# Rework of the first projection phase: PSUM tags split in two, output staging tiles re-homed, tensor-engine warm-up and early loads, pacing constant

A Trainium2 kernel in Tile, reviewed for correctness before it was run.

## The reference

~~~python
import math
import jax, jax.numpy as jnp
from jax import lax
import numpy as np
D_MODEL = 2048
BATCH = 1
SEQ = 512
DEPTH = 1
DEC_BATCH = 1
DEC_SEQ = 1024
PAST_LEN = 128
HEAD_DIM = 64
N_HEADS_A = 16
N_KV_HEADS_A = 4
GROUP_A = N_HEADS_A // N_KV_HEADS_A
WINDOW = 128
BLOCK = 128
N_HEADS_B = 8
D_A = N_HEADS_A * HEAD_DIM
D_KV_A = N_KV_HEADS_A * HEAD_DIM
D_B = N_HEADS_B * 2 * HEAD_DIM
D_MIX = D_A + D_B
SPLIT_WIDTHS = [D_A, D_KV_A, D_KV_A, D_A, D_B, D_B, D_B, D_B]
D_IN_PROJ = sum(SPLIT_WIDTHS)
SPLIT_POINTS = [int(c) for c in np.cumsum(SPLIT_WIDTHS)[:-1]]
NUM_BUCKETS = 32
MAX_DISTANCE = 128
EPS = 1e-6
kernel_name = "hymba_swa_sink_diffattn_t5bias_encoder"
def rms_norm(x, g):
    xf = x.astype(jnp.float32)
    y = xf * lax.rsqrt(jnp.mean(xf * xf, axis=-1, keepdims=True) + EPS)
    return (y * g.astype(jnp.float32)).astype(x.dtype)
def t5_bucket(rel):
    half = NUM_BUCKETS // 2
    max_exact = half // 2
    bucket = jnp.where(rel > 0, half, 0)
    n = jnp.abs(rel)
    nf = jnp.maximum(n, 1).astype(jnp.float32)
    large = max_exact + (jnp.log(nf / max_exact) / math.log(MAX_DISTANCE / max_exact)
                         * (half - max_exact)).astype(jnp.int32)
    large = jnp.minimum(large, half - 1)
    return bucket + jnp.where(n < max_exact, n, large)
def window_gqa(q, k, v, sink, rel_bias_a):
    B, S = q.shape[0], q.shape[1]
    nb = S // BLOCK
    qb = q.reshape(B, nb, BLOCK, N_KV_HEADS_A, GROUP_A, HEAD_DIM)
    pad = ((0, 0), (BLOCK, BLOCK), (0, 0), (0, 0))
    kp = jnp.pad(k, pad).reshape(B, nb + 2, BLOCK, N_KV_HEADS_A, HEAD_DIM)
    vp = jnp.pad(v, pad).reshape(B, nb + 2, BLOCK, N_KV_HEADS_A, HEAD_DIM)
    kb = jnp.concatenate([kp[:, :-2], kp[:, 1:-1], kp[:, 2:]], axis=2)
    vb = jnp.concatenate([vp[:, :-2], vp[:, 1:-1], vp[:, 2:]], axis=2)
    s = jnp.einsum('bnqhgd,bnkhd->bnhgqk', qb, kb).astype(jnp.float32) * (HEAD_DIM ** -0.5)
    qi = jnp.arange(BLOCK)[:, None]
    kj = jnp.arange(3 * BLOCK)[None, :]
    rel = kj - BLOCK - qi
    bias = rel_bias_a[t5_bucket(rel)].astype(jnp.float32)
    bias = bias.transpose(2, 0, 1).reshape(N_KV_HEADS_A, GROUP_A, BLOCK, 3 * BLOCK)
    kpos = jnp.arange(nb)[:, None] * BLOCK - BLOCK + kj
    valid = ((jnp.abs(rel) <= WINDOW)[None]
             & ((kpos >= 0) & (kpos < S))[:, None, :])
    s = jnp.where(valid[None, :, None, None], s + bias, -jnp.inf)
    sink_l = jnp.broadcast_to(sink.astype(jnp.float32).reshape(1, 1, N_KV_HEADS_A, GROUP_A, 1, 1),
                              s.shape[:-1] + (1,))
    p = jax.nn.softmax(jnp.concatenate([s, sink_l], axis=-1), axis=-1)[..., :-1]
    o = jnp.einsum('bnhgqk,bnkhd->bnqhgd', p.astype(v.dtype), vb)
    return o.reshape(B, S, D_A)
def diff_attention(q, k, v, lam, lam_init, subln_g, rel_bias_b):
    B, S = q.shape[0], q.shape[1]
    nb = S // BLOCK
    qb = q.reshape(B, nb, BLOCK, N_HEADS_B, 2, HEAD_DIM).transpose(1, 0, 2, 3, 4, 5)
    kpos = jnp.arange(S)
    scale = HEAD_DIM ** -0.5
    def one_block(args):
        qblk, n = args
        s = jnp.einsum('bqhcd,bkhcd->bhcqk', qblk, k).astype(jnp.float32) * scale
        qpos = n * BLOCK + jnp.arange(BLOCK)
        rel = kpos[None, :] - qpos[:, None]
        bias = rel_bias_b[t5_bucket(rel)].astype(jnp.float32).transpose(2, 0, 1)
        p = jax.nn.softmax(s + bias[None, :, None], axis=-1)
        pd = p[:, :, 0] - lam * p[:, :, 1]
        return jnp.einsum('bhqk,bkhe->bqhe', pd.astype(v.dtype), v)
    o = lax.map(one_block, (qb, jnp.arange(nb)))
    o = o.transpose(1, 0, 2, 3, 4).reshape(B, S, N_HEADS_B, 2 * HEAD_DIM)
    o = rms_norm(o, subln_g) * (1.0 - lam_init)
    return o.reshape(B, S, D_B)
def mixer_layer(x, layer_idx, norm_g, w_in, w_out, sink, lq1, lk1, lq2, lk2, subln_g, rel_bias):
    B, S, _ = x.shape
    h = rms_norm(x, norm_g) @ w_in
    qa, ka, va, ga, qb, kb, vb, gb = jnp.split(h, SPLIT_POINTS, axis=-1)
    oa = window_gqa(qa.reshape(B, S, N_HEADS_A, HEAD_DIM),
                    ka.reshape(B, S, N_KV_HEADS_A, HEAD_DIM),
                    va.reshape(B, S, N_KV_HEADS_A, HEAD_DIM),
                    sink, rel_bias[:, :N_HEADS_A])
    lam_init = 0.8 - 0.6 * math.exp(-0.3 * layer_idx)
    lam = (jnp.exp(jnp.sum(lq1.astype(jnp.float32) * lk1.astype(jnp.float32)))
           - jnp.exp(jnp.sum(lq2.astype(jnp.float32) * lk2.astype(jnp.float32))) + lam_init)
    ob = diff_attention(qb.reshape(B, S, N_HEADS_B, 2, HEAD_DIM),
                        kb.reshape(B, S, N_HEADS_B, 2, HEAD_DIM),
                        vb.reshape(B, S, N_HEADS_B, 2 * HEAD_DIM),
                        lam, lam_init, subln_g, rel_bias[:, N_HEADS_A:])
    mixed = jnp.concatenate([jax.nn.silu(ga) * oa, jax.nn.silu(gb) * ob], axis=-1)
    return x + mixed @ w_out
def encode(x, norm_g, w_in, w_out, sink, lambda_q1, lambda_k1, lambda_q2, lambda_k2, subln_g,
           rel_bias, final_g):
    for l in range(DEPTH):
        x = mixer_layer(x, l, norm_g[l], w_in[l], w_out[l], sink[l], lambda_q1[l], lambda_k1[l],
                        lambda_q2[l], lambda_k2[l], subln_g[l], rel_bias)
    return rms_norm(x, final_g)
def setup_inputs(seed: int = 0) -> dict:
    key = jax.random.key(seed)
    ks = jax.random.split(key, 13)
    f32 = jnp.float32
    return {
        "x_prompt": jax.random.normal(ks[0], (BATCH, SEQ, D_MODEL), f32),
        "x_sample": jax.random.normal(ks[1], (DEC_BATCH, DEC_SEQ, D_MODEL), f32),
        "norm_g": 1.0 + 0.05 * jax.random.normal(ks[2], (DEPTH, D_MODEL), f32),
        "w_in": jax.random.normal(ks[3], (DEPTH, D_MODEL, D_IN_PROJ), f32) * D_MODEL ** -0.5,
        "w_out": jax.random.normal(ks[4], (DEPTH, D_MIX, D_MODEL), f32) * D_MIX ** -0.5,
        "sink": 0.5 * jax.random.normal(ks[5], (DEPTH, N_HEADS_A), f32),
        "lambda_q1": 0.1 * jax.random.normal(ks[6], (DEPTH, HEAD_DIM), f32),
        "lambda_k1": 0.1 * jax.random.normal(ks[7], (DEPTH, HEAD_DIM), f32),
        "lambda_q2": 0.1 * jax.random.normal(ks[8], (DEPTH, HEAD_DIM), f32),
        "lambda_k2": 0.1 * jax.random.normal(ks[9], (DEPTH, HEAD_DIM), f32),
        "subln_g": 1.0 + 0.05 * jax.random.normal(ks[10], (DEPTH, 2 * HEAD_DIM), f32),
        "rel_bias": 0.1 * jax.random.normal(ks[11], (NUM_BUCKETS, N_HEADS_A + N_HEADS_B), f32),
        "final_g": 1.0 + 0.05 * jax.random.normal(ks[12], (D_MODEL,), f32),
    }
def reference(x_prompt, x_sample, norm_g, w_in, w_out, sink, lambda_q1, lambda_k1, lambda_q2,
              lambda_k2, subln_g, rel_bias, final_g):
    y_prompt = encode(x_prompt, norm_g, w_in, w_out, sink, lambda_q1, lambda_k1, lambda_q2,
                      lambda_k2, subln_g, rel_bias, final_g)
    y_sample = encode(x_sample, norm_g, w_in, w_out, sink, lambda_q1, lambda_k1, lambda_q2,
                      lambda_k2, subln_g, rel_bias, final_g)
    return (y_prompt, y_sample)
_drawn_inputs = setup_inputs
def setup_inputs(seed=0):
    import zlib
    import numpy as np
    out = dict(_drawn_inputs(seed))
    spreads = {}
    factors = {'sink': 8.0, 'lambda_q1': 6.483, 'lambda_k2': 8.0, 'subln_g': 3.083}
    for name, (base, spread) in spreads.items():
        noise = np.random.default_rng([zlib.crc32(name.encode()), seed]).standard_normal(out[name].shape)
        drawn = base * np.exp(spread * noise) if base else spread * noise
        out[name] = __import__('jax').numpy.asarray(drawn.astype(out[name].dtype))
    for name, factor in factors.items():
        out[name] = (out[name] * factor).astype(out[name].dtype)
    return out
~~~

## The kernel before

This version passed the check below.

~~~python
import math
from contextlib import ExitStack
import concourse.bass as bass
import concourse.tile as tile
from concourse import mybir
from concourse.masks import make_identity
from concourse._compat import with_exitstack
F32 = mybir.dt.float32
F32R = mybir.dt.float32r
AF = mybir.ActivationFunctionType
ALU = mybir.AluOpType
PSUM = bass.MemoryType.PSUM
DRAM = bass.MemoryType.DRAM
P = 128
DM = 2048
KT = DM // P
TC = 512
HB = 8
NKV = 4
GRP = 4
DH = 64
EPS = 1e-6
LAM_INIT = 0.8 - 0.6 * math.exp(-0.3 * 0)
MASKED = -1.0e30
C_QB, C_KB, C_QA, C_KA, C_GA, C_GB = 0, 8, 16, 24, 26, 34
N_FM = 42
LB = 2048
LA = 512
LATE = 4
GAP_AS = 2.1
GAP_BS = 1.05
GAP_AP = 1.7
GAP_BP = 1.3
def raw(ap):
    return ap.bitcast(F32)
@with_exitstack
def kernel_body(
    ctx: ExitStack,
    tc: tile.TileContext,
    xt_p: bass.AP,
    xt_s: bass.AP,
    norm_g: bass.AP,
    w_fm: bass.AP,
    w_v: bass.AP,
    w_o: bass.AP,
    sink: bass.AP,
    lq1: bass.AP,
    lk1: bass.AP,
    lq2: bass.AP,
    lk2: bass.AP,
    subln_g: bass.AP,
    rel_bias: bass.AP,
    final_g: bass.AP,
    oh_a: bass.AP,
    oh_b: bass.AP,
    yt_p: bass.AP,
    yt_s: bass.AP,
):
    nc = tc.nc
    V, S, T = nc.vector, nc.scalar, nc.tensor
    dma = nc.sync.dma_start
    pdma = nc.gpsimd.dma_start
    const = ctx.enter_context(tc.tile_pool(name="const", bufs=1))
    dram = ctx.enter_context(tc.tile_pool(name="dram", bufs=1, space=DRAM))
    ident = const.tile([P, P], F32, name="ident")
    make_identity(nc, ident)
    ones = const.tile([P, P], F32, name="ones")
    nc.gpsimd.memset(ones, 1.0)
    mhalf = const.tile([P, HB], F32, name="mhalf")
    nc.gpsimd.memset(mhalf, -0.5)
    eps = const.tile([P, 1], F32, name="eps")
    nc.gpsimd.memset(eps, EPS)
    ng = const.tile([P, KT], F32, name="ng")
    dma(out=ng, in_=norm_g)
    fg = const.tile([P, KT], F32, name="fg")
    sg = const.tile([P, 1], F32, name="sg")
    nsink = const.tile([P, 4 * NKV], F32, name="nsink")
    nlam = const.tile([P, 1], F32, name="nlam")
    lsum = const.tile([P, 2], F32, name="lsum")
    def constants():
        dma(out=fg, in_=final_g)
        dma(out=sg, in_=subln_g)
        V.tensor_scalar(out=sg, in0=sg, scalar1=0.5 * (1.0 - LAM_INIT), scalar2=None, op0=ALU.mult)
        dma(out=nsink, in_=sink.to_broadcast([P, 4 * NKV]))
        V.tensor_scalar(out=nsink, in0=nsink, scalar1=-1.0, scalar2=None, op0=ALU.mult)
        with tc.tile_pool(name="lam", bufs=1) as lp:
            lin = lp.tile([P, 4, DH], F32, name="lin")
            for n, src in enumerate((lq1, lk1, lq2, lk2)):
                dma(out=lin[:, n, :], in_=src.to_broadcast([P, DH]))
            lprod = lp.tile([P, DH], F32, name="lprod")
            for n in range(2):
                V.tensor_tensor_reduce(
                    out=lprod, in0=lin[:, 2 * n, :], in1=lin[:, 2 * n + 1, :], scale=1.0, scalar=0.0,
                    op0=ALU.mult, op1=ALU.add, accum_out=lsum[:, n:n + 1],
                )
        S.activation(out=lsum, in_=lsum, func=AF.Exp)
        V.tensor_tensor(out=nlam, in0=lsum[:, 1:2], in1=lsum[:, 0:1], op=ALU.subtract)
        V.tensor_scalar(out=nlam, in0=nlam, scalar1=LAM_INIT, scalar2=None, op0=ALU.subtract)
    rep_a = [dram.tile([P, LA], F32, name=f"rep_a{h}") for h in range(16)]
    rep_b = [dram.tile([P, LB], F32, name=f"rep_b{h}") for h in range(HB)]
    def bias_rows(psp, pool):
        constants()
        yield
        rb = const.tile([33, 24], F32, name="rb")
        nc.gpsimd.memset(rb[32:33], MASKED)
        dma(out=rb[0:32], in_=rel_bias)
        row_a = dram.tile([16, LA], F32, name="row_a")
        row_b = dram.tile([HB, LB], F32, name="row_b")
        for n in range(1 + LB // TC):
            oh = pool.tile([P, TC], F32, name="xr")
            dma(out=oh[0:33], in_=oh_a if n == 0 else oh_b[:, (n - 1) * TC:n * TC])
            m, heads = (16, rb[:, 0:16]) if n == 0 else (HB, rb[:, 16:24])
            ps = psp.tile([P, 512], F32, name="pp")
            T.matmul(ps[0:m, :], lhsT=heads, rhs=oh[0:33], start=True, stop=True)
            o = ev.tile([P, TC], F32, name="o", bufs=2)
            V.tensor_copy(o[0:m], ps[0:m, :])
            dma(out=row_a if n == 0 else row_b[:, (n - 1) * TC:n * TC], in_=o[0:m])
            yield
        for h in range(16):
            dma(out=rep_a[h], in_=row_a[h:h + 1, :].to_broadcast([P, LA]))
            yield
        for h in range(HB):
            dma(out=rep_b[h], in_=row_b[h:h + 1, :].to_broadcast([P, LB]))
            yield
    def toeplitz(rep, length, start, width):
        flat = rep.rearrange("a b -> (a b)")[P - 1:P - 1 + P * (length - 1)]
        return flat.rearrange("(p l) -> p l", l=length - 1)[:, start - P + 1:start - P + 1 + width]
    class Record:
        pass
    done = set()
    def make_batch(nm, xt, yt, ntok, normed):
        b = Record()
        b.nm, b.xt, b.yt, b.n, b.normed = nm, xt, yt, ntok, normed
        b.nch = ntok // TC
        b.nb = ntok // P
        b.fm = [dram.tile([P, ntok], F32, name=f"fm_{nm}{c}") for c in range(N_FM)]
        b.fml = [dram.tile([P, ntok], F32, name=f"fml_{nm}{c}") for c in range(C_GA)]
        b.v = [dram.tile([ntok, 2, 256], F32, name=f"v_{nm}{g}") for g in range(5)]
        b.mix = [[dram.tile([P, TC], F32, name=f"mix_{nm}{c}_{k}") for k in range(KT)] for c in range(b.nch)]
        return b
    bs = make_batch("s", xt_s, yt_s, 1024, False)
    bp_ = make_batch("p", xt_p, yt_p, 512, True)
    act = ctx.enter_context(tc.tile_pool(name="act", bufs=KT))
    ev = ctx.enter_context(tc.tile_pool(name="ev", bufs=2))
    nrm = ctx.enter_context(tc.tile_pool(name="nrm", bufs=1))
    def square(t, pool):
        sq = pool.tile([P, TC], F32, name="sq")
        S.activation(out=sq, in_=t, func=AF.Square)
        return sq
    def sum_squares(acc, t, first):
        if first:
            S.activation(out=acc, in_=t, func=AF.Square)
        else:
            V.tensor_tensor(out=acc, in0=acc, in1=square(t, ev), op=ALU.add)
    def rsqrt_mean(dst, src, n):
        S.activation(out=dst, in_=src, func=AF.Sqrt, scale=1.0 / n, bias=eps)
        V.reciprocal(out=dst, in_=dst)
    def rstd_cols(acc, psp):
        ps = psp.tile([P, 512], F32, name="pp")
        for t in range(TC // P):
            T.matmul(ps[:, t:t + 1], lhsT=acc[:, t * P:(t + 1) * P], rhs=ones[:, 0:1], start=True, stop=True)
        rc = nrm.tile([P, TC // P], F32, name="rc", bufs=3)
        rsqrt_mean(rc, ps[:, 0:TC // P], DM)
        return rc
    def rstd_rows(rc, psp, pool=None, **kw):
        ps = psp.tile([P, 512], F32, name="pp")
        for t in range(TC // P):
            T.matmul(ps[:, t * P:(t + 1) * P], lhsT=rc[:, t:t + 1].to_broadcast([P, P]), rhs=ident, start=True, stop=True)
        if pool is None:
            return ps
        rb = pool.tile([P, TC], F32, name="rb", **kw)
        V.tensor_copy(rb, ps)
        return rb
    def fetch(b, c, k, pool):
        xr = pool.tile([P, TC], F32, name="xr")
        dma(out=xr, in_=b.xt[k * P:(k + 1) * P, c * TC:(c + 1) * TC])
        return xr
    def new_chunk():
        ch = Record()
        ch.hi, ch.lo = [], []
        return ch
    def split_x(ch, xr, k, pool, scale=None):
        hi = pool.tile([P, TC], F32R, name="hi")
        lo = pool.tile([P, TC], F32R, name="lo")
        if scale is None:
            S.copy(out=hi, in_=xr)
            V.tensor_tensor(out=lo, in0=xr, in1=raw(hi), op=ALU.subtract)
        else:
            S.activation(out=hi, in_=xr, func=AF.Copy, scale=scale)
            V.scalar_tensor_tensor(out=lo, in0=xr, scalar=scale, in1=raw(hi), op0=ALU.mult, op1=ALU.subtract)
        ch.hi.append(hi)
        ch.lo.append(lo)
    def load_mix(b, c, pool):
        ch = new_chunk()
        yield ch
        for k in range(KT):
            hi = pool.tile([P, TC], F32R, name="hi")
            lo = pool.tile([P, TC], F32R, name="lo")
            dma(out=raw(lo), in_=b.mix[c][k])
            S.copy(out=hi, in_=raw(lo))
            V.tensor_tensor(out=lo, in0=raw(lo), in1=raw(hi), op=ALU.subtract)
            ch.hi.append(hi)
            ch.lo.append(lo)
            yield
    class Weights:
        def __init__(self, wp, order, loads, splits):
            self.wp, self.todo, self.loads, self.splits = wp, order, loads, splits
            self.raw, self.ready = [], []
        def load(self):
            while self.todo and len(self.raw) < self.loads:
                wr = self.wp.tile([P, 512], F32, name="wr", bufs=self.loads)
                src = self.todo.pop(0)
                dma(out=wr.rearrange("p (a c) -> p a c", a=src.shape[1]), in_=src)
                self.raw.append(wr)
        def split(self, n):
            while len(self.ready) < n and (self.raw or self.todo):
                self.load()
                wr = self.raw.pop(0)
                wh = self.wp.tile([P, 512], F32R, name="wh", bufs=self.splits)
                S.copy(out=wh, in_=wr)
                wl = self.wp.tile([P, 512], F32R, name="wl", bufs=self.splits)
                V.tensor_tensor(out=wl, in0=wr, in1=raw(wh), op=ALU.subtract)
                self.ready.append((wh, wl))
                self.load()
        def next(self, a, before=None):
            self.load()
            if before:
                before()
            self.split(self.splits)
            wh, wl = self.ready.pop(0)
            return tuple(t.rearrange("p (a c) -> p a c", a=a) for t in (wh, wl))
    def tiles_v():
        return [w_v[g][:, 2 * part:2 * part + 2, :] for g in range(5) for part in range(8)]
    def tiles_p(w, cs):
        return [w[c][:, 4 * part:4 * part + 4, :] for c in cs for part in range(4)]
    def project(chs, psp, wp, along=iter(()), ahead=iter(())):
        ps = [psp.tile([P, 512], F32, name="pp") for _ in chs]
        for part in range(4):
            for _ in range(4):
                next(ahead, None)
            wh, wl = wp.next(4)
            for j in range(4):
                k = 4 * part + j
                for n, ch in enumerate(chs):
                    T.matmul(ps[n], lhsT=wh[:, j, :], rhs=ch.hi[k], start=(k == 0), stop=False)
                    T.matmul(ps[n], lhsT=wh[:, j, :], rhs=ch.lo[k], start=False, stop=False)
                for n, ch in enumerate(chs):
                    T.matmul(ps[n], lhsT=wl[:, j, :], rhs=ch.hi[k], start=False, stop=(k == KT - 1))
                if k >= 4 and k % 2 == 0:
                    next(along, None)
                yield len(chs) * 3 * 0.216
        return ps
    def in_fm(b, chs, c, psp, wp):
        ps = yield from project(chs, psp, wp)
        gate = c >= C_GA
        f = 0.125 if c < C_KB or C_QA <= c < C_KA else 1.0
        for n, ch in enumerate(chs):
            sl = slice(n * TC, (n + 1) * TC)
            o = ev.tile([P, TC], F32, name="o", bufs=2)
            th = ev.tile([P, TC], F32, name="sq", bufs=2)
            hi = th.bitcast(F32R)
            h = ps[n]
            if not b.normed:
                V.scalar_tensor_tensor(out=o, in0=h, scalar=f, in1=b.rb[n], op0=ALU.mult, op1=ALU.mult)
                h = o
            if gate:
                S.activation(out=th, in_=h, func=AF.Tanh, scale=0.5)
                V.scalar_tensor_tensor(out=o, in0=th, scalar=1.0, in1=h, op0=ALU.add, op1=ALU.mult)
                pdma(out=b.fm[c][:, sl], in_=o)
                continue
            if b.normed:
                S.activation(out=hi, in_=h, func=AF.Copy, scale=f)
                V.scalar_tensor_tensor(out=o, in0=h, scalar=f, in1=th, op0=ALU.mult, op1=ALU.subtract)
            else:
                S.copy(out=hi, in_=o)
                V.tensor_tensor(out=o, in0=o, in1=th, op=ALU.subtract)
            pdma(out=b.fm[c][:, sl], in_=th)
            pdma(out=b.fml[c][:, sl], in_=o)
        done.add((b.nm, "fm", c))
    def in_v(b, chs, g, psp, wp, before=None):
        ps = [[psp.tile([P, 2, 256], F32, name="pp") for _ in range(2)] for _ in chs]
        for part in range(8):
            wh, wl = wp.next(2, before and (lambda: before(g, part)))
            for j in range(2):
                k = 2 * part + j
                for n, ch in enumerate(chs):
                    for t in range(4):
                        o = ps[n][t // 2][:, t % 2, :]
                        tok = slice(t * P, (t + 1) * P)
                        T.matmul(o, lhsT=ch.hi[k][:, tok], rhs=wh[:, j, :], start=(k == 0 and t % 2 == 0), stop=False,
                                 skip_group_check=True)
                        T.matmul(o, lhsT=ch.hi[k][:, tok], rhs=wl[:, j, :], start=False, stop=False,
                                 skip_group_check=True)
                        T.matmul(o, lhsT=ch.lo[k][:, tok], rhs=wh[:, j, :], start=False, stop=(k == KT - 1),
                                 skip_group_check=True)
                yield len(chs) * 12 * 0.109
        if before:
            before(g, 8)
        for n, ch in enumerate(chs):
            for t in range(4):
                o = ev.tile([P, 2, 256], F32, name="ov", bufs=2)
                f = 1.0 if b.normed else b.rc[n][:, t:t + 1]
                h = ps[n][t // 2][:, t % 2, :]
                S.activation(out=o[:, 0, :].bitcast(F32R), in_=h, func=AF.Copy, scale=f)
                V.scalar_tensor_tensor(out=o[:, 1, :], in0=h, scalar=f, in1=o[:, 0, :], op0=ALU.mult, op1=ALU.subtract)
                tok = slice(n * TC + t * P, n * TC + (t + 1) * P)
                pdma(out=b.v[g][tok], in_=o)
        done.add((b.nm, "v", g))
    def in_v_all(b, chs, psp, wp, before=None):
        for g in range(5):
            yield from in_v(b, chs, g, psp, wp, before)
    order_fm = []
    for pr in range(2):
        order_fm += [C_KA + pr] + [C_QA + 4 * pr + j for j in range(4)] + [C_GA + 4 * pr + j for j in range(4)]
    for h in range(HB):
        order_fm += [C_KB + h, C_QB + h, C_GB + h]
    def in_fm_all(b, chs, psp, wp):
        for c in order_fm:
            yield from in_fm(b, chs, c, psp, wp)
    def out_proj(b, c, mix, psp, wp, yp, before):
        y = []
        ch = next(mix)
        acc = yp.tile([P, TC], F32, name="acc", bufs=1)
        for d in range(KT):
            xr = yp.tile([P, TC], F32, name="xr", bufs=2)
            dma(out=xr, in_=b.xt[d * P:(d + 1) * P, c * TC:(c + 1) * TC])
            ps = yield from project([ch], psp, wp, before, mix)
            y.append(yp.tile([P, TC], F32, name="y", bufs=KT))
            V.tensor_tensor(out=y[d], in0=ps[0], in1=xr, op=ALU.add)
            sum_squares(acc, y[d], d == 0)
        def finish(spread):
            rc = rstd_cols(acc, psp)
            yield
            r = rstd_rows(rc, psp, nrm if spread else None, bufs=2)
            for d in range(KT):
                yield
                V.scalar_tensor_tensor(out=y[d], in0=y[d], scalar=fg[:, d:d + 1], in1=r, op0=ALU.mult, op1=ALU.mult)
                pdma(out=b.yt[d * P:(d + 1) * P, c * TC:(c + 1) * TC], in_=y[d])
        return finish
    def need(*keys):
        for k in keys:
            while k not in done:
                yield None
    def attention_a(b, at, gap, pss, pst, pso, psp):
        n, nb = b.n, b.nb
        nv = 2 if b.normed else 1
        def load_head(kv):
            lo_rows = slice(DH, P) if kv % 2 == 0 else slice(0, DH)
            rows = slice(0, DH) if kv % 2 == 0 else slice(DH, P)
            feat = slice((kv % 2) * DH, (kv % 2 + 1) * DH)
            kk = at.tile([P, n], F32R, name="kk", bufs=nv)
            vv = at.tile([P, nb, P], F32R, name="vv", bufs=nv)
            for x, part, half, fm in ((0, slice(0, DH), rows, b.fm), (1, slice(DH, P), lo_rows, b.fml)):
                dma(out=raw(kk)[part], in_=fm[C_KA + kv // 2][feat, :])
                dma(out=raw(vv)[:, :, half], in_=b.v[0][:, x, kv * DH:(kv + 1) * DH].rearrange("(j p) d -> p j d", p=P))
            bias = at.tile([P, GRP, 384], F32, name="bias", bufs=nv)
            for g in range(GRP):
                dma(out=bias[:, g, :], in_=toeplitz(rep_a[kv * GRP + g], LA, 127, 384))
            return kk, bias, vv
        def load_q(kv, i):
            qq = at.tile([P, 2, GRP, P], F32R, name="qq", bufs=2)
            for g2 in range(2):
                for x, fm in enumerate((b.fm, b.fml)):
                    src = fm[C_QA + 2 * kv + g2][:, i * P:(i + 1) * P].rearrange("(g d) t -> d g t", d=DH)
                    dma(out=raw(qq)[0:DH, x, 2 * g2:2 * g2 + 2, :], in_=src)
                    dma(out=raw(qq)[DH:P, x, 2 * g2:2 * g2 + 2, :], in_=src)
            return qq
        def scores(u):
            kv, i, gp = u.at
            kk, bias, _ = u.head
            u.k0 = max(i - 1, 0)
            u.nk = (min(i + 1, nb - 1) - u.k0 + 1) * P
            nk, keys = u.nk, slice(u.k0 * P, u.k0 * P + u.nk)
            b0 = (u.k0 - i + 1) * P
            ns = nsink[:, kv * GRP + 2 * gp:kv * GRP + 2 * gp + 2]
            rows = slice(0, DH) if kv % 2 == 0 else slice(DH, P)
            gr = (kv // 2) * GRP + 2 * gp
            u.gt = at.tile([P, 256], F32, name="gt", bufs=3)
            for g in range(2):
                dma(out=u.gt[rows, g * P:(g + 1) * P], in_=b.fm[C_GA + gr + g][rows, i * P:(i + 1) * P])
            nm = at.tile([P, 2], F32, name="nm", bufs=3)
            z = at.tile([P, 2], F32, name="z", bufs=3)
            t = u.t = at.tile([P, 2, 384], F32, name="t", bufs=3)
            for g in range(2):
                s = pss.tile([P, 512], F32, name="s")
                for x in range(2):
                    T.matmul(s[:, 0:nk], lhsT=u.q[:, x, 2 * gp + g, :], rhs=kk[:, keys], start=(x == 0), stop=(x == 1))
                V.tensor_tensor_reduce(
                    out=t[:, g, 0:nk], in0=s[:, 0:nk], in1=bias[:, 2 * gp + g, b0:b0 + nk], scale=-1.0,
                    scalar=ns[:, g:g + 1], op0=ALU.add, op1=ALU.min, accum_out=nm[:, g:g + 1],
                )
                S.activation(out=t[:, g, 0:nk], in_=t[:, g, 0:nk], func=AF.Exp, scale=-1.0,
                             bias=nm[:, g:g + 1], accum_out=z[:, g:g + 1])
            V.tensor_tensor(out=nm, in0=nm, in1=ns, op=ALU.subtract)
            S.activation(out=nm, in_=nm, func=AF.Exp)
            V.tensor_tensor(out=z, in0=z, in1=nm, op=ALU.add)
            V.reciprocal(out=z, in_=z)
            for g in range(2):
                V.tensor_scalar(out=t[:, g, 0:nk], in0=t[:, g, 0:nk], scalar1=z[:, g:g + 1], scalar2=None, op0=ALU.mult)
        def turn(u, j0, j1):
            if j0 == 0:
                u.ph = at.tile([P, 3, 2, P], F32R, name="ph", bufs=2)
                u.pl = at.tile([P, 3, 2, P], F32R, name="pl", bufs=2)
            tp = pst.tile([P, 2, 2, P], F32, name="tp")
            for j in range(j0, j1):
                for g in range(2):
                    T.transpose(out=tp[:, j - j0, g, :], in_=u.t[:, g, j * P:(j + 1) * P], identity=ident)
            tp = tp[:, 0:j1 - j0]
            S.copy(out=u.ph[:, j0:j1], in_=tp)
            V.tensor_tensor(out=u.pl[:, j0:j1], in0=tp, in1=raw(u.ph)[:, j0:j1], op=ALU.subtract)
        def values(u):
            kv, i, gp = u.at
            vv = u.head[2]
            lo_rows = slice(DH, P) if kv % 2 == 0 else slice(0, DH)
            rows = slice(0, DH) if kv % 2 == 0 else slice(DH, P)
            gr = (kv // 2) * GRP + 2 * gp
            o = pso.tile([P, 512], F32, name="o_ps")[:, 0:256]
            for j in range(u.nk // P):
                T.matmul(o, lhsT=vv[:, u.k0 + j, :], rhs=u.ph[:, j].rearrange("p g q -> p (g q)"), start=(j == 0), stop=False)
                T.matmul(o, lhsT=vv[:, u.k0 + j, :], rhs=u.pl[:, j].rearrange("p g q -> p (g q)"), start=False,
                         stop=(j == u.nk // P - 1))
            gt = u.gt
            oa = at.tile([P, 256], F32, name="oa", bufs=2)
            S.copy(out=oa[rows], in_=o[lo_rows])
            V.tensor_tensor(out=oa[rows], in0=o[rows], in1=oa[rows], op=ALU.add)
            V.scalar_tensor_tensor(out=oa[rows], in0=oa[rows], scalar=0.5, in1=gt[rows], op0=ALU.mult, op1=ALU.mult)
            c, ii = i // (TC // P), i % (TC // P)
            for g in range(2):
                pdma(out=b.mix[c][gr + g][rows, ii * P:(ii + 1) * P], in_=oa[rows, g * P:(g + 1) * P])
        def follow(prev, last):
            if last:
                values(last)
                yield gap
            if prev:
                turn(prev, 0, 2)
                yield gap
                if prev.nk > 2 * P:
                    turn(prev, 2, 3)
                    yield gap
        yield from need((b.nm, "v", 0))
        prev = last = None
        for kv in range(NKV):
            gr = (kv // 2) * GRP
            yield from need((b.nm, "fm", C_KA + kv // 2), *((b.nm, "fm", C_QA + 2 * kv + j) for j in range(2)),
                            *((b.nm, "fm", C_GA + gr + g) for g in range(GRP)))
            loaded = load_head(kv)
            for i in range(nb):
                q = load_q(kv, i)
                for gp in range(2):
                    u = Record()
                    u.at, u.head, u.q = (kv, i, gp), loaded, q
                    scores(u)
                    yield gap
                    yield from follow(prev, last)
                    prev, last = u, prev
        yield from follow(prev, last)
        yield from follow(None, prev)
        done.add((b.nm, "a"))
    def attention_b(b, at, gap, pss, pst, pso, psp):
        n, nb = b.n, b.nb
        nq = nb // 4
        nv = 3 if b.normed else 2
        sw = n + (nb - 1) * P
        def load_head(h):
            hd = Record()
            hd.h = h
            hd.kk = at.tile([P, 2, n], F32R, name="kk", bufs=2)
            for part, fm in ((slice(0, DH), b.fm), (slice(DH, P), b.fml)):
                dma(out=raw(hd.kk)[part], in_=fm[C_KB + h].rearrange("(m d) t -> d m t", d=DH))
            hd.strip = at.tile([P, sw], F32, name="strip", bufs=2)
            dma(out=hd.strip, in_=toeplitz(rep_b[h], LB, 1023 - (nb - 1) * P, sw))
            hd.q = [load_q(hd, 0)]
            vg, vo = 1 + h // 2, (h % 2) * P
            hd.v_hi = at.tile([P, nb, P], F32R, name="v_hi", bufs=nv)
            hd.v_lo = at.tile([P, nb, P], F32R, name="v_lo", bufs=nv)
            for x, t in enumerate((hd.v_hi, hd.v_lo)):
                dma(out=raw(t), in_=b.v[vg][:, x, vo:vo + P].rearrange("(j p) d -> p j d", p=P))
            hd.z0 = at.tile([P, nb], F32, name="z0", bufs=4)
            return hd
        def load_q(hd, j):
            qq = at.tile([P, 2, 2, 2 * P], F32R, name="qq", bufs=2)
            for x, fm in enumerate((b.fm, b.fml)):
                src = fm[C_QB + hd.h][:, j * 2 * P:(j + 1) * 2 * P].rearrange("(m d) t -> d m t", d=DH)
                dma(out=raw(qq)[0:DH, :, x, :], in_=src)
                dma(out=raw(qq)[DH:P, :, x, :], in_=src)
            return qq
        def scores(u, m):
            if m == 0:
                u.nm = at.tile([P, 2], F32, name="nm", bufs=3)
                u.z = at.tile([P, 2], F32, name="z", bufs=3)
            x0 = (nb - 1 - u.i) * P
            tok = slice((u.i % 2) * P, (u.i % 2 + 1) * P)
            s = pss.tile([P, n], F32, name="s")
            for a in range(n // 512):
                sl = slice(a * 512, (a + 1) * 512)
                for x in range(2):
                    T.matmul(s[:, sl], lhsT=u.q[:, m, x, tok], rhs=u.head.kk[:, m, sl], start=(x == 0), stop=(x == 1))
            t = at.tile([P, n], F32, name=f"t{m}", bufs=3 - m)
            V.tensor_tensor_reduce(
                out=t, in0=s, in1=u.head.strip[:, x0:x0 + n], scale=-1.0, scalar=3.0e38,
                op0=ALU.add, op1=ALU.min, accum_out=u.nm[:, m:m + 1],
            )
            z0, z1 = u.head.z0[:, u.i:u.i + 1], u.z[:, 0:1]
            S.activation(out=t, in_=t, func=AF.Exp, scale=-1.0, bias=u.nm[:, m:m + 1], accum_out=z1 if m else z0)
            if m == 0:
                u.p = t
            else:
                V.reciprocal(out=z1, in_=z1)
                V.scalar_tensor_tensor(out=u.z[:, 1:2], in0=z0, scalar=nlam[:, 0:1], in1=z1, op0=ALU.mult, op1=ALU.mult)
                V.scalar_tensor_tensor(out=u.p, in0=t, scalar=u.z[:, 1:2], in1=u.p, op0=ALU.mult, op1=ALU.add)
        def turn(u, kq):
            qi = u.i % 2
            if qi == 0:
                u.pair.pts.append((at.tile([P, 4, 2, P], F32R, name="ph", bufs=nq + 1), at.tile([P, 4, 2, P], F32R, name="pl", bufs=nq + 1)))
            tp = pst.tile([P, 4, P], F32, name="tp")
            for j in range(4):
                kk = kq * 4 + j
                T.transpose(out=tp[:, j, :], in_=u.p[:, kk * P:(kk + 1) * P], identity=ident)
            ph, pl = u.pair.pts[kq]
            S.copy(out=ph[:, :, qi, :], in_=tp)
            V.tensor_tensor(out=pl[:, :, qi, :], in0=tp, in1=raw(ph)[:, :, qi, :], op=ALU.subtract)
        def values(pr, part):
            c, odd = pr.i0 // 4, (pr.i0 // 2) % 2
            if part == 0 and odd == 0:
                pr.head.o = pso.tile([P, 512], F32, name="o_ps")
            oo = pr.head.o[:, odd * 256:(odd + 1) * 256]
            per = nb // 4
            for kk in range(part * per, (part + 1) * per):
                ph, pl = (x[:, kk % 4, :, :].rearrange("p a q -> p (a q)") for x in pr.pts[kk // 4])
                T.matmul(oo, lhsT=pr.head.v_hi[:, kk, :], rhs=ph, start=(kk == 0), stop=False)
                T.matmul(oo, lhsT=pr.head.v_hi[:, kk, :], rhs=pl, start=False, stop=False)
                T.matmul(oo, lhsT=pr.head.v_lo[:, kk, :], rhs=ph, start=False, stop=(kk == nb - 1))
            if part == 3 and odd == 1:
                if c == 0:
                    pr.head.osb = at.tile([P, n], F32, name="osb", bufs=nv - 1)
                S.copy(out=pr.head.osb[:, c * TC:(c + 1) * TC], in_=pr.head.o)
                if c == b.nch - 1:
                    post.append([4, normalise(pr.head)])
        def normalise(hd):
            h = hd.h
            ssq = pst.tile([P, 4, P], F32, name="tp")[:, 0, 0:nb]
            for c in range(b.nch):
                sq = ev.tile([P, TC], F32, name="sq", bufs=2)
                S.activation(out=sq, in_=hd.osb[:, c * TC:(c + 1) * TC], func=AF.Square)
                for t in range(TC // P):
                    i = c * (TC // P) + t
                    T.matmul(ssq[:, i:i + 1], lhsT=sq[:, t * P:(t + 1) * P], rhs=ones[:, 0:1], start=True, stop=True)
            rc = at.tile([P, nb], F32, name="rc", bufs=2)
            V.scalar_tensor_tensor(out=rc, in0=hd.z0, scalar=eps[:, 0:1], in1=hd.z0, op0=ALU.mult, op1=ALU.mult)
            V.scalar_tensor_tensor(out=rc, in0=ssq, scalar=1.0 / P, in1=rc, op0=ALU.mult, op1=ALU.add)
            nc.gpsimd.tensor_tensor(out=rc, in0=rc, in1=mhalf[:, 0:nb], op=ALU.pow)
            gates = []
            for c in range(b.nch):
                sl = slice(c * TC, (c + 1) * TC)
                gates.append(at.tile([P, TC], F32, name="nt", bufs=2))
                dma(out=gates[c], in_=b.fm[C_GB + h][:, sl])
            yield 6
            for c, gt in enumerate(gates):
                sl = slice(c * TC, (c + 1) * TC)
                r = pst.tile([P, 4, P], F32, name="tp")
                for t in range(4):
                    i = c * 4 + t
                    T.matmul(r[:, t, :], lhsT=rc[:, i:i + 1].to_broadcast([P, P]), rhs=ident, start=True, stop=True)
                V.scalar_tensor_tensor(out=gt, in0=gt, scalar=sg[:, 0:1], in1=hd.osb[:, sl], op0=ALU.mult, op1=ALU.mult)
                V.tensor_tensor(out=gt, in0=gt, in1=r.rearrange("p a q -> p (a q)"), op=ALU.mult)
                pdma(out=b.mix[c][8 + h], in_=gt)
                yield 2
        post = []
        def slot():
            for x in post:
                x[0] -= 1
            while post and post[0][0] <= 0:
                x = post.pop(0)
                wait = next(x[1], None)
                if wait is not None:
                    post.append([wait, x[1]])
            return gap
        def keys_of(h):
            return [(b.nm, "v", 1 + h // 2)] + [(b.nm, "fm", c + h) for c in (C_KB, C_QB, C_GB)]
        def turns(u):
            for kq in range(nq):
                turn(u, kq)
                yield
            if u.i % 2 == 1:
                ready.extend((u.pair, part) for part in range(4))
        ready, behind, pair, ahead = [], [], None, None
        for h in range(HB):
            if ahead is None:
                yield from need(*keys_of(h))
                ahead = load_head(h)
            hd, ahead = ahead, None
            for i in range(nb):
                if i % 2 == 0:
                    pair = Record()
                    pair.head, pair.i0, pair.pts = hd, i, []
                    q = hd.q.pop(0)
                    if i + 2 < nb:
                        hd.q.append(load_q(hd, i // 2 + 1))
                if i == nb - 2 and h + 1 < HB and not any(k not in done for k in keys_of(h + 1)):
                    ahead = load_head(h + 1)
                u = Record()
                u.head, u.i, u.q, u.pair = hd, i, q, pair
                steps = turns(behind.pop(0)) if len(behind) == 2 else iter(())
                for m in range(2):
                    scores(u, m)
                    yield slot()
                    for _ in steps:
                        yield slot()
                        break
                for _ in steps:
                    yield slot()
                for _ in range(2):
                    if ready:
                        values(*ready.pop(0))
                        yield slot()
                behind.append(u)
        for u in behind:
            for _ in turns(u):
                yield slot()
        for x in ready:
            values(*x)
            yield slot()
        while post:
            yield slot()
        done.add((b.nm, "b"))
    ps_pool = lambda name, bufs, side="right": tc.tile_pool(name=name, bufs=bufs, side=side, space=PSUM, reuse_waits="tile")
    def attention(b, which, gap, s_bufs, t_bufs, psp):
        with tc.tile_pool(name=f"at_{b.nm}", bufs=1, side="right", reuse_waits="tile") as at, \
                ps_pool(f"pss_{b.nm}", s_bufs) as pss, ps_pool(f"pst_{b.nm}", t_bufs) as pst, ps_pool(f"pso_{b.nm}", 1) as pso:
            yield from which(b, at, gap, pss, pst, pso, psp)
    def drive(main, side):
        owed = 0.0
        live = [main, side]
        stuck = [False, False]
        while any(live):
            n = 0 if live[0] and (owed > 0 or not live[1]) else 1
            if live[1 - n] and (not live[n] or stuck[n]):
                n = 1 - n
            assert not stuck[n] or not stuck[1 - n]
            try:
                c = next(live[n])
            except StopIteration:
                live[n] = None
                stuck = [False, False]
                continue
            if c is None:
                stuck[n] = True
            else:
                stuck[1 - n] = False
                owed = owed + c if n else max(owed - c, -1.0)
    def run(g):
        for _ in g:
            pass
    w_pool = lambda name, bufs: tc.tile_pool(name=name, bufs=bufs, reuse_waits="tile")
    with tc.tile_pool(name="act2", bufs=KT, side="right", reuse_waits="tile") as act2, w_pool("wp1", 2) as wp1:
        wp = Weights(wp1, tiles_v() + tiles_p(w_fm, order_fm), 3, 2)
        with tc.tile_pool(name="xraw1", bufs=9, side="right", reuse_waits="tile") as xraw, ps_pool("psv", 8, "left") as psp:
            chs = [new_chunk(), new_chunk()]
            accs = [xraw.tile([P, TC], F32, name="acc", bufs=2) for _ in chs]
            bias = bias_rows(psp, xraw)
            squares = []
            def before(g, part):
                if g > 0:
                    next(bias, None)
                    return
                late = squares[:] if part == 8 else squares[:-LATE]
                del squares[:len(late)]
                for n, sq in late:
                    V.tensor_tensor(out=accs[n], in0=accs[n], in1=sq, op=ALU.add)
                if part == 8:
                    bs.rc = [rstd_cols(acc, psp) for acc in accs]
                    return
                for k in (2 * part, 2 * part + 1):
                    for n in range(2):
                        xr = fetch(bs, n, k, xraw)
                        split_x(chs[n], xr, k, (act, act2)[n], ng[:, k:k + 1])
                        if k == 0:
                            sum_squares(accs[n], xr, True)
                        else:
                            squares.append((n, square(xr, xraw)))
            run(in_v_all(bs, chs, psp, wp, before))
            run(bias)
            bs.rb = [rstd_rows(rc, psp, nrm, bufs=2) for rc in bs.rc]
        with ps_pool("psp1", 4, "left") as psp, ExitStack() as held:
            raws = []
            def side():
                yield from attention(bs, attention_a, GAP_AS, 2, 1, psp)
                xraw = held.enter_context(tc.tile_pool(name="xraw2", bufs=KT, side="right", reuse_waits="tile"))
                acc = xraw.tile([P, TC], F32, name="acc", bufs=1)
                for k in range(KT):
                    raws.append(fetch(bp_, 0, k, xraw))
                    sum_squares(acc, raws[k], k == 0)
                    yield 1.0
                rb = rstd_rows(rstd_cols(acc, psp), psp, xraw, bufs=1)
                for k in range(KT):
                    V.scalar_tensor_tensor(out=raws[k], in0=raws[k], scalar=ng[:, k:k + 1], in1=rb,
                                           op0=ALU.mult, op1=ALU.mult)
                    yield 1.0
            drive(in_fm_all(bs, chs, psp, wp), side())
            ch_p = new_chunk()
            for k in range(KT):
                split_x(ch_p, raws[k], k, act)
    with w_pool("wp2", 3) as wp2, ps_pool("psp2", 2, "left") as psp:
        wp = Weights(wp2, tiles_v() + tiles_p(w_fm, order_fm) + 3 * tiles_p(w_o, range(KT)), 3, 3)
        def main():
            yield from in_v_all(bp_, [ch_p], psp, wp)
            yield from in_fm_all(bp_, [ch_p], psp, wp)
            yield from need(("s", "a"), ("s", "b"))
            with tc.tile_pool(name="yp", bufs=1, reuse_waits="tile") as yp:
                left = iter(())
                for c in range(2):
                    left = (yield from out_proj(bs, c, load_mix(bs, c, act), psp, wp, yp, left))(True)
                yield from need(("p", "a"), ("p", "b"))
                with tc.tile_pool(name="act3", bufs=KT, side="right", reuse_waits="tile") as act3:
                    mix = load_mix(bp_, 0, act3)
                    run((yield from out_proj(bp_, 0, mix, psp, wp, yp, left))(False))
        def side():
            yield from attention(bs, attention_b, GAP_BS, 2, 1, psp)
            yield from attention(bp_, attention_a, GAP_AP, 3, 2, psp)
            yield from attention(bp_, attention_b, GAP_BP, 3, 2, psp)
        drive(main(), side())
_OUTS = [(2048, 512), (2048, 1024)]
def _buckets(rel):
    import numpy as np
    n = np.abs(rel)
    large = 8 + sum((n >= t).astype(np.int64) for t in (12, 16, 23, 32, 46, 64, 91))
    return np.where(rel > 0, 16, 0) + np.where(n < 8, n, large)
def _tables():
    import numpy as np
    rel_a = np.arange(LA) - 255
    rows_a = np.where(np.abs(rel_a) <= 128, _buckets(rel_a), 32)
    rel_b = np.arange(LB) - 1023
    rows = np.arange(33)[:, None]
    return (rows == rows_a[None]).astype(np.float32), (rows == _buckets(rel_b)[None]).astype(np.float32)
def _layout(inputs):
    import numpy as np
    a = {k: np.asarray(v) for k, v in inputs.items()}
    w = a["w_in"][0]
    qa, ka, va, ga, qb, kb, vb, gb = np.split(w, np.cumsum([1024, 256, 256, 1024, 1024, 1024, 1024])[:7], axis=1)
    perm = []
    for pr in range(2):
        for g in range(4):
            for half in range(2):
                h = (2 * pr + half) * 4 + g
                perm.extend(range(h * 64, h * 64 + 64))
    perm = np.array(perm)
    fm = np.concatenate([qb, kb, qa, ka, ga[:, perm], gb], axis=1)
    pack = lambda m, f: m.reshape(KT, P, m.shape[1] // f, f).transpose(2, 1, 0, 3)
    wo = a["w_out"][0]
    wo = np.concatenate([wo[perm], wo[1024:]], axis=0)
    oh_a, oh_b = _tables()
    cols = lambda v: v.reshape(-1, P).T
    return {
        "xt_p": a["x_prompt"][0].T,
        "xt_s": a["x_sample"][0].T,
        "norm_g": cols(a["norm_g"][0]),
        "w_fm": pack(fm, 128),
        "w_v": pack(np.concatenate([va, vb], axis=1), 256),
        "w_o": pack(wo, 128),
        "sink": a["sink"],
        "lq1": a["lambda_q1"],
        "lk1": a["lambda_k1"],
        "lq2": a["lambda_q2"],
        "lk2": a["lambda_k2"],
        "subln_g": cols(a["subln_g"][0]),
        "rel_bias": a["rel_bias"],
        "final_g": cols(a["final_g"]),
        "oh_a": oh_a,
        "oh_b": oh_b,
    }
def kernel(**inputs):
    import numpy as _np
    import concourse.bacc as _bacc
    import concourse.tile as _tile
    from concourse import mybir as _mybir
    from concourse.bass_utils import run_bass_kernel_spmd as _run
    nc = _bacc.Bacc("TRN2", target_bir_lowering=False, num_devices=1)
    arrays, args = {}, []
    for name, v in _layout(inputs).items():
        v = _np.ascontiguousarray(v)
        arrays[f"in_{name}_dram"] = v
        args.append(nc.dram_tensor(f"in_{name}_dram", v.shape, _mybir.dt.from_np(v.dtype), kind="ExternalInput").ap())
    for i, shape in enumerate(_OUTS):
        args.append(nc.dram_tensor(f"out_{i}_dram", shape, F32, kind="ExternalOutput").ap())
    with _tile.TileContext(nc) as tc:
        kernel_body(tc, *args)
    r = _run(nc, [arrays], core_ids=[0])
    return tuple(_np.ascontiguousarray(r.results[0][f"out_{i}_dram"].T)[None] for i in range(2))
~~~

## The change

The change aims to shorten the start of the kernel. PSUM in the value-projection phase is divided into two alternating groups of four banks, so that one group of columns accumulates while the previous one is evacuated. Staging tiles for the evacuation are spread over more slots, the tensor engine is warmed with identity matmuls, and the first weight loads go through the scalar queue beside the first activation loads. The row-broadcast rstd is computed earlier, and the window attention is paced a little faster against the projection.

~~~diff
--- before.py
+++ after.py
@@ -26,9 +26,9 @@
 N_FM = 42
 LB = 2048
 LA = 512
 LATE = 4
-GAP_AS = 2.1
+GAP_AS = 1.9
 GAP_BS = 1.05
 GAP_AP = 1.7
 GAP_BP = 1.3
 def raw(ap):
@@ -109,9 +109,9 @@
         for n in range(1 + LB // TC):
             oh = pool.tile([P, TC], F32, name="xr")
             dma(out=oh[0:33], in_=oh_a if n == 0 else oh_b[:, (n - 1) * TC:n * TC])
             m, heads = (16, rb[:, 0:16]) if n == 0 else (HB, rb[:, 16:24])
-            ps = psp.tile([P, 512], F32, name="pp")
+            ps = psp.tile([P, 512], F32, name="p0", bufs=4)
             T.matmul(ps[0:m, :], lhsT=heads, rhs=oh[0:33], start=True, stop=True)
             o = ev.tile([P, TC], F32, name="o", bufs=2)
             V.tensor_copy(o[0:m], ps[0:m, :])
             dma(out=row_a if n == 0 else row_b[:, (n - 1) * TC:n * TC], in_=o[0:m])
@@ -154,17 +154,17 @@
             V.tensor_tensor(out=acc, in0=acc, in1=square(t, ev), op=ALU.add)
     def rsqrt_mean(dst, src, n):
         S.activation(out=dst, in_=src, func=AF.Sqrt, scale=1.0 / n, bias=eps)
         V.reciprocal(out=dst, in_=dst)
-    def rstd_cols(acc, psp):
-        ps = psp.tile([P, 512], F32, name="pp")
+    def rstd_cols(acc, psp, name="pp"):
+        ps = psp.tile([P, 512], F32, name=name, bufs=4 if name != "pp" else None)
         for t in range(TC // P):
             T.matmul(ps[:, t:t + 1], lhsT=acc[:, t * P:(t + 1) * P], rhs=ones[:, 0:1], start=True, stop=True)
         rc = nrm.tile([P, TC // P], F32, name="rc", bufs=3)
         rsqrt_mean(rc, ps[:, 0:TC // P], DM)
         return rc
-    def rstd_rows(rc, psp, pool=None, **kw):
-        ps = psp.tile([P, 512], F32, name="pp")
+    def rstd_rows(rc, psp, pool=None, name="pp", **kw):
+        ps = psp.tile([P, 512], F32, name=name, bufs=4 if name != "pp" else None)
         for t in range(TC // P):
             T.matmul(ps[:, t * P:(t + 1) * P], lhsT=rc[:, t:t + 1].to_broadcast([P, P]), rhs=ident, start=True, stop=True)
         if pool is None:
             return ps
@@ -202,16 +202,16 @@
             ch.hi.append(hi)
             ch.lo.append(lo)
             yield
     class Weights:
-        def __init__(self, wp, order, loads, splits):
-            self.wp, self.todo, self.loads, self.splits = wp, order, loads, splits
+        def __init__(self, wp, order, loads, splits, queue=dma):
+            self.wp, self.todo, self.loads, self.splits, self.queue = wp, order, loads, splits, queue
             self.raw, self.ready = [], []
         def load(self):
             while self.todo and len(self.raw) < self.loads:
                 wr = self.wp.tile([P, 512], F32, name="wr", bufs=self.loads)
                 src = self.todo.pop(0)
-                dma(out=wr.rearrange("p (a c) -> p a c", a=src.shape[1]), in_=src)
+                self.queue(out=wr.rearrange("p (a c) -> p a c", a=src.shape[1]), in_=src)
                 self.raw.append(wr)
         def split(self, n):
             while len(self.ready) < n and (self.raw or self.todo):
                 self.load()
@@ -256,9 +256,9 @@
         f = 0.125 if c < C_KB or C_QA <= c < C_KA else 1.0
         for n, ch in enumerate(chs):
             sl = slice(n * TC, (n + 1) * TC)
             o = ev.tile([P, TC], F32, name="o", bufs=2)
-            th = ev.tile([P, TC], F32, name="sq", bufs=2)
+            th = ev.tile([P, TC], F32, name="th", bufs=2)
             hi = th.bitcast(F32R)
             h = ps[n]
             if not b.normed:
                 V.scalar_tensor_tensor(out=o, in0=h, scalar=f, in1=b.rb[n], op0=ALU.mult, op1=ALU.mult)
@@ -276,10 +276,11 @@
                 V.tensor_tensor(out=o, in0=o, in1=th, op=ALU.subtract)
             pdma(out=b.fm[c][:, sl], in_=th)
             pdma(out=b.fml[c][:, sl], in_=o)
         done.add((b.nm, "fm", c))
-    def in_v(b, chs, g, psp, wp, before=None):
-        ps = [[psp.tile([P, 2, 256], F32, name="pp") for _ in range(2)] for _ in chs]
+    def in_v(b, chs, g, psp, wp, out, bank, before=None):
+        bufs = 4 if len(chs) > 1 else None
+        ps = [[psp.tile([P, 2, 256], F32, name=bank(g), bufs=bufs) for _ in range(2)] for _ in chs]
         for part in range(8):
             wh, wl = wp.next(2, before and (lambda: before(g, part)))
             for j in range(2):
                 k = 2 * part + j
@@ -297,19 +298,19 @@
         if before:
             before(g, 8)
         for n, ch in enumerate(chs):
             for t in range(4):
-                o = ev.tile([P, 2, 256], F32, name="ov", bufs=2)
+                o = out(t)
                 f = 1.0 if b.normed else b.rc[n][:, t:t + 1]
                 h = ps[n][t // 2][:, t % 2, :]
                 S.activation(out=o[:, 0, :].bitcast(F32R), in_=h, func=AF.Copy, scale=f)
                 V.scalar_tensor_tensor(out=o[:, 1, :], in0=h, scalar=f, in1=o[:, 0, :], op0=ALU.mult, op1=ALU.subtract)
                 tok = slice(n * TC + t * P, n * TC + (t + 1) * P)
                 pdma(out=b.v[g][tok], in_=o)
         done.add((b.nm, "v", g))
-    def in_v_all(b, chs, psp, wp, before=None):
+    def in_v_all(b, chs, psp, wp, out, bank=lambda g: "pp", before=None):
         for g in range(5):
-            yield from in_v(b, chs, g, psp, wp, before)
+            yield from in_v(b, chs, g, psp, wp, out, bank, before)
     order_fm = []
     for pr in range(2):
         order_fm += [C_KA + pr] + [C_QA + 4 * pr + j for j in range(4)] + [C_GA + 4 * pr + j for j in range(4)]
     for h in range(HB):
@@ -652,36 +653,45 @@
         for _ in g:
             pass
     w_pool = lambda name, bufs: tc.tile_pool(name=name, bufs=bufs, reuse_waits="tile")
     with tc.tile_pool(name="act2", bufs=KT, side="right", reuse_waits="tile") as act2, w_pool("wp1", 2) as wp1:
-        wp = Weights(wp1, tiles_v() + tiles_p(w_fm, order_fm), 3, 2)
-        with tc.tile_pool(name="xraw1", bufs=9, side="right", reuse_waits="tile") as xraw, ps_pool("psv", 8, "left") as psp:
+        wp = Weights(wp1, tiles_v() + tiles_p(w_fm, order_fm), 3, 2, S.dma_start)
+        with tc.tile_pool(name="xraw1", bufs=8, side="right", reuse_waits="tile") as xraw, ps_pool("psv", 8, "left") as psp:
             chs = [new_chunk(), new_chunk()]
             accs = [xraw.tile([P, TC], F32, name="acc", bufs=2) for _ in chs]
             bias = bias_rows(psp, xraw)
             squares = []
+            begin = psp.tile([P, 512], F32, name="p1", bufs=4)
+            for n in range(20):
+                T.matmul(begin[:, 0:P], lhsT=ident, rhs=ident, start=True, stop=True)
+            firsts = [fetch(bs, n, 0, xraw) for n in range(2)]
+            wp.load()
+            wp.queue = dma
             def before(g, part):
                 if g > 0:
                     next(bias, None)
+                    if (g, part) == (1, 7):
+                        bs.rb = [rstd_rows(rc, psp, nrm, name="p0", bufs=2) for rc in bs.rc]
                     return
                 late = squares[:] if part == 8 else squares[:-LATE]
                 del squares[:len(late)]
                 for n, sq in late:
                     V.tensor_tensor(out=accs[n], in0=accs[n], in1=sq, op=ALU.add)
                 if part == 8:
-                    bs.rc = [rstd_cols(acc, psp) for acc in accs]
+                    bs.rc = [rstd_cols(acc, psp, "p1") for acc in accs]
                     return
                 for k in (2 * part, 2 * part + 1):
                     for n in range(2):
-                        xr = fetch(bs, n, k, xraw)
+                        xr = firsts[n] if k == 0 else fetch(bs, n, k, xraw)
                         split_x(chs[n], xr, k, (act, act2)[n], ng[:, k:k + 1])
                         if k == 0:
                             sum_squares(accs[n], xr, True)
                         else:
                             squares.append((n, square(xr, xraw)))
-            run(in_v_all(bs, chs, psp, wp, before))
+            pair = lambda pool, name, bufs: pool.tile([P, TC], F32, name=name, bufs=bufs).rearrange("p (x d) -> p x d", x=2)
+            out = lambda t: pair(xraw, "ov", 4) if t % 2 == 0 else pair(ev, ("o", "th")[t // 2], 2)
+            run(in_v_all(bs, chs, psp, wp, out, lambda g: f"p{g % 2}", before))
             run(bias)
-            bs.rb = [rstd_rows(rc, psp, nrm, bufs=2) for rc in bs.rc]
         with ps_pool("psp1", 4, "left") as psp, ExitStack() as held:
             raws = []
             def side():
                 yield from attention(bs, attention_a, GAP_AS, 2, 1, psp)
@@ -702,9 +712,10 @@
                 split_x(ch_p, raws[k], k, act)
     with w_pool("wp2", 3) as wp2, ps_pool("psp2", 2, "left") as psp:
         wp = Weights(wp2, tiles_v() + tiles_p(w_fm, order_fm) + 3 * tiles_p(w_o, range(KT)), 3, 3)
         def main():
-            yield from in_v_all(bp_, [ch_p], psp, wp)
+            out = lambda t: ev.tile([P, TC], F32, name=("o", "th")[t % 2], bufs=2).rearrange("p (x d) -> p x d", x=2)
+            yield from in_v_all(bp_, [ch_p], psp, wp, out)
             yield from in_fm_all(bp_, [ch_p], psp, wp)
             yield from need(("s", "a"), ("s", "b"))
             with tc.tile_pool(name="yp", bufs=1, reuse_waits="tile") as yp:
                 left = iter(())
~~~

## The check

The check is the build for the chip, then a run in the instruction-level simulator with its race detector on. The run must end, and the outputs must be finite and agree with the reference within bounds. The ways it can end:

A. it passes
B. a data race: two accesses to the same memory (SBUF, PSUM or DRAM) that nothing orders, a PSUM bank conflict among them
C. a semaphore race: a wait that different increments can meet, or an increment or clear that is not ordered with a wait and can change what the wait sees
D. deadlock or hang: instructions wait on each other for ever, whether the build finds the cycle, the simulator stops, or the run times out
E. NaN or inf turns up in an output or on the way
F. wrong values: finite, but they differ from the reference by more than the check allows
G. a read of memory that was never written or still holds another tile's data, or an access out of bounds
H. the build refuses the kernel: no space, an operand or instruction that the hardware rules do not allow, or a check of the builder such as low-precision accumulation
I. the chip stops the program with an error

## The review, before the run

**PSUM in `psv`.** Every tile of this pool is now tagged `p0` or `p1` with `bufs=4`, which makes 8 banks. No `pp` request remains there: `bias_rows`, `rstd_cols(acc, psp, "p1")`, `rstd_rows(..., name="p0")`, `begin` and `bank(g)` all name one of the two.

Live counts in program order:
- g=0 holds four `p0`. `begin` and the two `rstd_cols` tiles use `p1`, and each is finished before g=1 writes its four `p1`.
- During g=1, `before(1, 0)` runs `constants()`. Parts 1 to 5 run the five one-hot matmuls on `p0`, and part 7 runs two `rstd_rows` on `p0`.
- The four `p0` of g=0 were evacuated earlier in program order, and each later `p0` tile is copied out at once.
- g=2 then takes four `p0`. From there `bias` only issues DMAs, so no fifth tile of either tag is ever live.

The bias generator has 1+5+16+8 = 30 yields against 36 calls, and `run(bias)` drains any rest.

**Written bits.** `begin` leaves 128 columns marked and is never read. The g=1 tile that reuses its bank starts with `start=(k == 0 and t % 2 == 0)`. By the Trainium skill's "PSUM" page, that clears the whole bank's bits in the quadrants written. The odd half then overwrites on its first matmul, as it did before.

**`sq` and `xr`, now 8 slots.** The list keeps four squares and adds four per part. Counts after each part are 2, 6, 8, 8, and so on. In part 2 the adds of s0 and s1 come before the creation of s8 and s9, which need those slots. The fit is exact, with no cycle. Each `xr` is consumed right after its fetch. `firsts` are the first two `xr` tiles and are used first.

**Staging tiles.** One g needs 8 outputs: four `ov`, two `o` and two `th`. Both halves of each are written before `pdma(out=b.v[g][tok], in_=o)`. `o` is shared with `bias_rows`, and every use there ends in a DMA before the next is needed. The `ov` tiles now sit in `xraw1`, whose space goes to the attention pool while a store may be pending. Tile tracks that read; the `oa` tiles in the attention pools already relied on the same thing.

**SBUF space, phase 1 (KiB per partition).** `act` 64, `act2` 64, `ev` 12, `nrm` about 4, `wp1` 14, `xraw1` (2+8+8+4)×2 = 44, constants about 1.5, `lam` 1.25. The total is about 205. The skill's "SBUF" page gives about 208 usable on trn2. `ev` stays at six 2 KiB slots (`o`, `th`, `sq` instead of `o`, `sq`, `ov`). The tighter later phases, about 207 to 208, are therefore unchanged.

**rstd order.** `bs.rc` is set in `before(0, 8)`, ahead of the g=0 evacuation that reads it. `bs.rb` is set at (1, 7) and first read in `in_fm`. `rc` has three slots and `rb` two, which is enough.

**Queue change.** `wp.load()` sends three weight tiles through `S.dma_start`, then `wp.queue = dma`. The slots are reused only after `S.copy` and the subtract have read them. `self.queue` is an instance attribute, so no extra `self` is bound.

**Pacing.** `GAP_AS` only changes the interleaving. `in_fm_all` never yields None, so the assertion in `drive` cannot fire. Around the side's `rstd_cols`, `pp` has at most 2+1 live of 4. `raws` is complete before `split_x`, because `drive` ends only when both generators have.

**Python and shapes.** `rearrange("p (x d) -> p x d", x=2)` gives [P, 2, 256], which matches the DRAM slice. `out`, `pair` and `xraw` are local wherever they are reassigned. The arithmetic is the same, so the error stays as before.

**Least trusted place.** The explicit `bufs=None` passed for `pp`, together with the unread `begin` tile. Both depend on the builder being indifferent to them. `begin` being held by a Python name should not pin its slot: `chs` also holds all its `act` tiles while `ch_p` reuses their slots, and that version passed.

Chances: A 0.90, B 0.02, C 0.01, D 0.03, E 0.005, F 0.01, G 0.01, H 0.01, I 0.005.

Forecast: A

## The result

The version passed the check. It also gave the right result on a Trainium2 chip.

## Which parts matter

Each of these was run through the same check:

- the change without its part at lines 675 to 706 (from `xr = fetch(bs, n, k, xraw)`) of the kernel before: was refused by the build ("IndexError: list index out of range /   line 690, in kernel_body: run(in_v_all(bs, chs, psp, wp, before)) /   line 653, in run: for _ in g:")

## Why

The full version passed the check and gave the right result on a Trainium2 chip. The mechanisms below are read from the code. The one partial run tests only the call wiring.

**PSUM split.** `psv` has 8 slots, now divided into `p0` and `p1` with four each. Columns g=0 hold four `p0`; `bank` is `lambda g: f"p{g % 2}"`, so g=1 takes four `p1`. `begin` and the two `rstd_cols(acc, psp, "p1")` tiles come earlier in code order than the first matmul of g=1, and none has a later reader. During g=1 the `p0` tag serves seven short tiles: five in `bias_rows` at parts 1 to 5, and two in `rstd_rows` at part 7. The evacuation of g=0 precedes them in code order, and each is copied out at once. So no slot waits for a release that lies later in the code. One request left as `pp` in this pool would have asked for a third set of slots beyond the eight (not run).

**Bits of the reused bank.** `begin` is never read. A later tile in its bank opens with `start=(k == 0 and t % 2 == 0)`, which clears the bank's written-bits before its own data arrives.

**Squares in 8 slots.** Part 0 appends 2 and every later part appends 4. `late = squares[:] if part == 8 else squares[:-LATE]` keeps four back, so the counts after parts 0 to 3 are 2, 6, 8, 8. The adds that free old slots precede the new squares in code order. With 7 slots, the last square of part 2 would need a slot whose freeing add stands in part 3. Whether that only stalls or is refused is not run.

**Staging.** With two chunks, one g needs four `ov`, two `o` and two `th`, exactly the slots available. `S.activation(out=o[:, 0, :].bitcast(F32R), in_=h, func=AF.Copy, scale=f)` and the subtract after it fill both halves before `pdma(out=b.v[g][tok], in_=o)` reads them. Tile's slot release orders the next use behind that store.

**rstd moved earlier.** `bs.rc` is set in `before(0, 8)`, before the g=0 evacuation reads it. `bs.rb` is made at `(g, part) == (1, 7)` inside the phase, and `in_fm` reads it only in the next one. Its two copies live in `nrm`, which outlasts `psv`.

**Weights on two queues.** `wp.load()` issues the first three tiles through `S.dma_start`, then `wp.queue = dma`. Each tile is read by `S.copy` and the subtract through Tile's tracking, whichever queue filled it.

**Call wiring.** `in_v_all` gained `out` and `bank` ahead of `before`. Without the part at lines 675 to 706, the old call `run(in_v_all(bs, chs, psp, wp, before))` meets the new signature. Then `before` lands in `out`, and the parameter `before` stays `None`. No `split_x` runs, so the chunk lists stay empty and the first `ch.hi[k]` fails. That fits "IndexError: list index out of range". The first call of the full change passes `out`, `bank` and `before` by position, and the lists are filled.

**Not settled.** The partial run says nothing about slots, banks or queues. Whether the warm-up, the second queue or `GAP_AS = 1.9` saves time is not shown. The exact SBUF margin is not shown either, only that the build fitted.

## On a chip

The new alternation lets the tensor engine write one group of banks while the scalar and vector engines read the other group. The Trainium skill's "PSUM" page says that the hardware does not arbitrate a collision within one bank and quadrant; the two groups are different banks, and the check's race detector covers bank conflicts. The chip run shown also gave the right result. Nothing shown gives a timing.

## The review in hindsight

The review was right. The deciding step was the count of live tiles per tag in code order: "no fifth tile of either tag is ever live" follows from placing `begin` and the two `rstd_cols` tiles before the first writes of g=1, and the five one-hot matmuls and the two `rstd_rows` tiles after the evacuation of g=0. The square count, "2, 6, 8, 8", closed another place where a reduced slot number might have stopped the build.

The place it trusted least, `bufs=None` for `pp` and the unread `begin` tile, turned out harmless. Its argument from `chs`, which also keeps names on tiles whose slots are reused, was a sound use of the version that had passed.

One gap is that it never walked the arguments of `in_v_all` at both call sites, though the signature changed by position. The partial run shows that the first call, left in the old form, stops the build.

## What to carry to other kernels

When a helper gains a positional parameter ahead of an optional one, check every call against the new signature: the run with the old calls kept put a callback in the wrong place and left the operand lists empty. When one PSUM tag is split into several, the banks taken by the slots of all tags, together with those of other PSUM pools open at the same time, must fit the 8 banks. Count the live tiles per tag in code order, short-lived helper tiles included.
